# A change to a kernel

A Trainium2 kernel in Tile. Each change is traced through the code before it is run; then its result is given, and at the end why.

## The inputs

From the reference program:

~~~python
D_MODEL = 1024
BATCH = 1
SEQ = 1024
DEPTH = 2
DEC_BATCH = 1
DEC_SEQ = 64
PAST_LEN = 512
CHUNK = 64
N_MIXERS = 2
N_ATTN_LAYERS = (DEPTH + 1) // 2
N_SSM_LAYERS = DEPTH // 2
N_HEADS = 16
N_KV_HEADS = 4
HEAD_DIM = D_MODEL // N_HEADS
Q_PER_KV = N_HEADS // N_KV_HEADS
QKV_DIM = (N_HEADS + 2 * N_KV_HEADS) * HEAD_DIM
ROT_DIM = HEAD_DIM // 4
ROPE_THETA = 500000.0
WINDOW = 128
BAND_CHUNKS = WINDOW // CHUNK
GROUP_SIZE = 16
N_GROUPS = D_MODEL // GROUP_SIZE
STATE_DIM = 64
D_FF = 2816
CONV_WIDTH = 3
NORM_EPS = 1e-6
NEG_INF = -1e30
kernel_name = 'swa_sink_s5_convffn_stream_step'
_drawn_inputs = setup_inputs
def setup_inputs(seed: int = 0) -> dict:
    key = jax.random.key(seed)
    ks = iter(jax.random.split(key, 40))
    f32 = jnp.float32
    def nrm(shape, scale=1.0):
        return jax.random.normal(next(ks), shape, f32) * scale
    na, ns = N_ATTN_LAYERS, N_SSM_LAYERS
    win_rows = min(WINDOW, PAST_LEN)
    lam_im = jnp.pi * jnp.arange(STATE_DIM, dtype=f32)[None, None, :] + nrm((ns, N_GROUPS, STATE_DIM), 0.01)
    return {
        'x_prompt': nrm((BATCH, SEQ, D_MODEL)),
        'x_sample': nrm((DEC_BATCH, DEC_SEQ, D_MODEL)),
        'cache_k': nrm((na, DEC_BATCH, win_rows, N_KV_HEADS, HEAD_DIM)),
        'cache_v': nrm((na, DEC_BATCH, win_rows, N_KV_HEADS, HEAD_DIM)),
        'state_ssm_re': nrm((ns, DEC_BATCH, N_GROUPS, STATE_DIM), 0.5),
        'state_ssm_im': nrm((ns, DEC_BATCH, N_GROUPS, STATE_DIM), 0.5),
        'cache_conv': nrm((DEPTH, DEC_BATCH, CONV_WIDTH - 1, 2 * D_FF)),
        'g_pre_mix': 1.0 + nrm((DEPTH, D_MODEL), 0.05),
        'g_post_mix': 1.0 + nrm((DEPTH, D_MODEL), 0.05),
        'g_pre_ffn': 1.0 + nrm((DEPTH, D_MODEL), 0.05),
        'g_post_ffn': 1.0 + nrm((DEPTH, D_MODEL), 0.05),
        'w_qkv': nrm((na, D_MODEL, QKV_DIM), D_MODEL ** -0.5),
        'b_qkv': nrm((na, QKV_DIM), 0.02),
        'attn_sinks': nrm((na, N_HEADS), 0.5),
        'w_o': nrm((na, D_MODEL, D_MODEL), D_MODEL ** -0.5),
        'b_o': nrm((na, D_MODEL), 0.02),
        'ssm_lam_re': -0.5 + nrm((ns, N_GROUPS, STATE_DIM), 0.01),
        'ssm_lam_im': lam_im,
        'ssm_log_dt': jax.random.uniform(next(ks), (ns, N_GROUPS), f32, math.log(1e-3), math.log(1e-1)),
        'ssm_b_re': nrm((ns, N_GROUPS, STATE_DIM, GROUP_SIZE), (2 * GROUP_SIZE) ** -0.5),
        'ssm_b_im': nrm((ns, N_GROUPS, STATE_DIM, GROUP_SIZE), (2 * GROUP_SIZE) ** -0.5),
        'ssm_c_re': nrm((ns, N_GROUPS, GROUP_SIZE, STATE_DIM), (2 * STATE_DIM) ** -0.5),
        'ssm_c_im': nrm((ns, N_GROUPS, GROUP_SIZE, STATE_DIM), (2 * STATE_DIM) ** -0.5),
        'ssm_d': nrm((ns, D_MODEL)),
        'w_glu': nrm((ns, D_MODEL, 2 * D_MODEL), D_MODEL ** -0.5),
        'b_glu': nrm((ns, 2 * D_MODEL), 0.02),
        'w_up': nrm((DEPTH, D_MODEL, 2 * D_FF), D_MODEL ** -0.5),
        'conv_w': nrm((DEPTH, CONV_WIDTH, 2 * D_FF), CONV_WIDTH ** -0.5),
        'conv_b': nrm((DEPTH, 2 * D_FF), 0.02),
        'w_down': nrm((DEPTH, D_FF, D_MODEL), D_FF ** -0.5),
    }
def setup_inputs(seed=0):
    import zlib
    import numpy as np
    out = dict(_drawn_inputs(seed))
    spreads = {}
    factors = {'attn_sinks': 8.0, 'ssm_lam_re': 15.91, 'b_glu': 3.101}
    for name, (base, spread) in spreads.items():
        noise = np.random.default_rng([zlib.crc32(name.encode()), seed]).standard_normal(out[name].shape)
        drawn = base * np.exp(spread * noise) if base else spread * noise
        out[name] = jnp.asarray(drawn.astype(out[name].dtype))
    for name, factor in factors.items():
        out[name] = (out[name] * factor).astype(out[name].dtype)
    return out
~~~

## The kernel

This version passes the check below. Parts that the changes do not touch are left out, as marked.

~~~python
import math
from contextlib import ExitStack, contextmanager
import concourse.bass as bass
import concourse.tile as tile
from concourse import mybir
from concourse._compat import with_exitstack
F32 = mybir.dt.float32
F32R = mybir.dt.float32r
I32 = mybir.dt.int32
AF = mybir.ActivationFunctionType
ALU = mybir.AluOpType
AX = mybir.AxisListType
P = 128
D = 1024
KD = 8
SEQ, DEC, PAST = 1024, 64, 512
T = SEQ + DEC
BLK = [(0, 384), (384, 384), (768, 320)]
DFF = 2816
KF = DFF // P
MAGIC = 0x5F3759DF
AHEAD = 2
LOW = 1500
NC_ = 137
OBC, OCC, OTB = 128, 256, 384
PRM = 660
HALVES = ((slice(0, 64), slice(64, 128)), (slice(64, 128), slice(0, 64)))
class Core:
    def __init__(self, ctx, tc, a):
        self.ctx, self.tc, self.nc, self.a = ctx, tc, tc.nc, a
        nc = self.nc
        pool = lambda n, **k: ctx.enter_context(tc.tile_pool(name=n, bufs=1, **k))
        self.ready, self.wsrc = [], [("w_qk", 8), ("w_qk", 9), ("w_v", 0), ("w_v", 1)] + [("w_qk", m) for m in range(KD)]
        self.wsrc += [("w_o", m) for m in range(KD)]
        for i in range(2):
            for c in range(KF // 2 + 1):
                if c < KF // 2:
                    self.wsrc += [("w_up", i, m + e) for m in (2 * c, 2 * c + 1) for e in (0, KF)]
                if c > 0:
                    self.wsrc += [("w_down", i, 2 * c - 2 + e) for e in range(2)]
            if i == 0:
                self.wsrc.append(None)
                self.wsrc += [("w_glu", m + e) for m in range(KD) for e in (0, KD)]
        self.const = pool("const")
        self.wts = pool("wts")
        self.blk = pool("blk")
        self.yp = pool("yp")
        self.tmp = pool("tmp")
        self.small = pool("small")
        self.ps = pool("ps", space=bass.MemoryType.PSUM)
        self.dram = pool("dr", space=bass.MemoryType.DRAM)
        jp = self.col_minus_row()
        self.ident = self.const.tile([P, P], F32, name="ident")
        nc.vector.tensor_scalar(self.ident, jp, 0.0, None, op0=ALU.is_equal)
        self.ones = self.const.tile([P, 1], F32, name="ones")
        nc.vector.memset(self.ones, 1.0 / D)
        self.eps = self.const.tile([P, 1], F32, name="eps")
        nc.vector.memset(self.eps, 1e-6)
        pp = a["pp"]
        self.pp = self.const.tile([P, pp.shape[1]], F32, name="ppt")
        nc.gpsimd.dma_start(self.pp, pp)
        self.nsnk = self.const.tile([P, 8], F32, name="nsnk")
        nc.vector.tensor_scalar(self.nsnk, self.pp[:, PPO["snk"]:PPO["snk"] + 8], -1.0, None, op0=ALU.mult)
    def col_minus_row(self):
        jp = self.t4([P, P], "jp", I32)
        self.nc.gpsimd.iota(jp, pattern=[[1, P]], base=0, channel_multiplier=-1)
        return jp
    def bt(self, pool, b, name, dt=F32):
        n = BLK[b][1]
        if b < 2:
            return pool.tile([P, KD, n], dt, name=name, tag=pool.name + "A", bufs=4 if pool is self.blk else 2)
        return pool.tile([P, KD, n], dt, name=name, tag=pool.name + "B", bufs=2 if pool is self.blk else 1)
    def t4(self, shape, name, dt=F32):
        return self.tmp.tile(shape, dt, name=name, tag="t4", bufs=5)
    def big(self, shape, name, dt=F32R):
        return self.wts.tile(shape, dt, name=name, tag="big", bufs=6)
    @contextmanager
    def later(self, n):
        p = self.tc.cur_priority
        self.tc.cur_priority = p + n
        yield
        self.tc.cur_priority = p
    @contextmanager
    def boundary(self):
        with self.tc.tile_pool(name="bd", bufs=1) as self.bd:
            yield
    def n2(self, n, name):
        return self.bd.tile([P, 2, n], F32, name=name, bufs=2)
    def pt(self, shape, name):
        return self.prep.tile(shape, F32, name=name, tag="pt", bufs=2)
    def mm_ps(self, name="mm"):
        return self.ps.tile([P, 512], F32, name=name, tag="mm", bufs=6)
    def sm_ps(self, name, i):
        return self.ps.tile([P, 512], F32, name=name, tag=f"sm{i}", bufs=1)
    @staticmethod
    def staged(units, lag=1):
        live = []
        for u in units + [None] * 8:
            if u is not None:
                live.append(u)
            for v in list(reversed(live)):
                if next(v, StopIteration) is StopIteration:
                    live.remove(v)
    @staticmethod
    def tail_order(n, k):
        return [(m, b) for m in range(n - k) for b in range(3)] + [(m, b) for b in range(3) for m in range(n - k, n)]
    def unit(self, src):
        self.load_ahead(1 + AHEAD)
        x, w = self.ready.pop(0)
        assert x is src or x == src, "order of use"
        return w
    def load_ahead(self, n):
        while len(self.wsrc) and len(self.ready) < n and self.wsrc[0] is not None:
            x = self.wsrc.pop(0)
            self.ready.append((x, self.load_unit(x)))
    def load_unit(self, src):
        nc = self.nc
        ap = self.a[src[0]]
        for i in src[1:]:
            ap = ap[i]
        raw = self.wts.tile([P, D], F32, name="raw", bufs=2)
        nc.sync.dma_start(raw, ap)
        w = self.big([P, 2, D], "whl")
        nc.scalar.activation(w[:, 0], raw, AF.Copy)
        nc.vector.tensor_sub(w[:, 1], raw, w[:, 0].bitcast(F32))
        return w
    def mm3(self, out, w, sl, xh, xl, start, stop):
        nc = self.nc
        nc.tensor.matmul(out, w[:, 0, sl], xl, start=start, stop=False)
        nc.tensor.matmul(out, w[:, 0, sl], xh, start=False, stop=False)
        nc.tensor.matmul(out, w[:, 1, sl], xh, start=False, stop=stop)
    def rstd(self, src, n, tag, root, extra=False, bcast=True, slow=False):
        nc = self.nc
        adder = nc.gpsimd if slow else nc.vector
        acc = self.n2(n, tag)
        nc.scalar.activation(acc, src[:, 0:2], AF.Square)
        for q in range(1, 4):
            sq = self.n2(n, tag)
            nc.scalar.activation(sq, src[:, 2 * q:2 * q + 2], AF.Square)
            adder.tensor_add(acc, acc, sq)
        adder.tensor_add(acc[:, 0], acc[:, 0], acc[:, 1])
        cuts = [(c, min(c + P, n)) for c in range(0, n, P)] + ([(n - P, n)] if extra else [])
        pr = self.sm_ps("pr", int(tag == "sqb"))
        st = pr[:, 384:]
        for i, (c, e) in enumerate(cuts):
            nc.tensor.matmul(st[:e - c, i:i + 1], acc[:, 0, c:e], self.ones, start=True, stop=True)
        nt = len(cuts)
        v = self.small.tile([P, 4, 4], F32, name="nv" + tag, bufs=1 if tag == "sqa" else 3)
        x, hx, r, t = (v[:, i, :nt] for i in range(4))
        if root:
            k, w = n // P, n % P
            parts = [(slice(0, P), slice(0, k))]
            if w:
                nc.vector.memset(v, 1.0)
                parts += [(slice(0, w), slice(k, k + 1))] + ([(slice(0, P), slice(k + 1, nt))] if extra else [])
            for p, c in parts:
                nc.scalar.activation(x[p, c], st[:, :nt][p, c], AF.Sqrt, bias=self.eps[p])
                nc.vector.tensor_scalar(hx[p, c], st[:, :nt][p, c], 1e-6, -0.5, op0=ALU.add, op1=ALU.mult)
            nc.vector.reciprocal(r, x)
            self.refine(r, t, hx)
        else:
            self.inv_root(n, extra, nt, st, v, x, hx, r, t)
        for i, (c, e) in enumerate(cuts[:(n + P - 1) // P] if bcast else []):
            w = e - c
            nc.tensor.transpose(pr[:, c:e], r[:w, i:i + 1].to_broadcast([w, P]), self.ident[:w, :w])
        return pr, r
    def refine(self, r, t, hx):
        nc = self.nc
        nc.vector.tensor_mul(t, r, r)
        nc.vector.tensor_mul(t, t, hx)
        nc.vector.scalar_tensor_tensor(r, t, 1.5, r, op0=ALU.add, op1=ALU.mult)
    def inv_root(self, n, extra, nt, st, v, x, hx, r, t):
        nc = self.nc
        if n % P:
# ... lines 175 to 177 left out
            nc.vector.tensor_scalar(x[:n % P, k:k + 1], st[:n % P, k:k + 1], 1e-6, None, op0=ALU.add)
            if extra:
                nc.vector.tensor_scalar(x[:, k + 1:], st[:, k + 1:nt], 1e-6, None, op0=ALU.add)
        else:
            nc.vector.tensor_scalar(x, st[:, :nt], 1e-6, None, op0=ALU.add)
        ri = r.bitcast(I32)
        nc.vector.tensor_scalar(ri, x.bitcast(I32), 1, None, op0=ALU.logical_shift_right)
        nc.vector.tensor_scalar(hx, x, -0.5, None, op0=ALU.mult)
        nc.vector.tensor_scalar(ri, ri, -1.0, float(MAGIC), op0=ALU.mult, op1=ALU.add)
        for _ in range(3):
            self.refine(r, t, hx)
    def pre_norm(self, xt, b, g, rb, root=True, extra=False):
        nc = self.nc
        t0, n = BLK[b]
        hh, hl = self.bt(self.blk, b, "hh", F32R), self.bt(self.blk, b, "hl", F32R)
        for k in range(KD):
            gk = g[:, k:k + 1]
            nc.scalar.activation(hh[:, k], xt[:, k], AF.Copy, scale=gk)
            nc.vector.scalar_tensor_tensor(hl[:, k], xt[:, k], gk, hh[:, k].bitcast(F32), op0=ALU.mult, op1=ALU.subtract)
        pr, r = self.rstd(xt, n, "sqb", root, extra)
        nc.scalar.activation(rb[:, t0:t0 + n], pr[:, :n], AF.Copy)
        return hh, hl, r
    def post_norm(self, y, b, g, xsrc, root, roomy):
        nc = self.nc
        n = BLK[b][1]
        xs = []
        for q in range(0, 4, 2) if roomy else range(4):
            w = 4 if roomy else 2
            xl = self.big([P, w, n], "xl", F32) if roomy else self.n2(n, "xl")
            nc.sync.dma_start(xl, xsrc[:, 2 * q:2 * q + w])
            xs += [xl[:, i:i + 2] for i in range(0, w, 2)]
        pr, _ = self.rstd(y, n, "sqa", root)
        for q in range(4):
            for k in range(2 * q, 2 * q + 2):
                nc.vector.scalar_tensor_tensor(y[:, k], y[:, k], g[:, k:k + 1], pr[:, :n], op0=ALU.mult, op1=ALU.mult)
            (nc.vector if q % 2 else nc.gpsimd).tensor_add(y[:, 2 * q:2 * q + 2], y[:, 2 * q:2 * q + 2], xs[q])
    def ffn(self, i, h, rb, after, side=None):
        nc, tc, a = self.nc, self.tc, self.a
        off = PPO
        cw = lambda j, m: self.pp[:, off["cw"] + (i * 3 + j) * 44 + m:off["cw"] + (i * 3 + j) * 44 + m + 1]
        cb = lambda m: self.pp[:, off["cb"] + i * 44 + m:off["cb"] + i * 44 + m + 1]
        y = [None] * 3
        cst = self.small.tile([P, 44, 2, 2], F32, name="cst", bufs=1)
        def up_start(m):
            w = self.unit(("w_up", i, m))
            u = self.t4([P, T + 4], "u")
            nc.vector.memset(u[:, 0:2], 0.0)
            c0 = off["cc"] + (i * 44 + m) * 2
            nc.vector.tensor_copy(u[:, SEQ + 2:SEQ + 4], self.pp[:, c0:c0 + 2])
            return w, u
        def up_block(w, u, b):
            t0, n = BLK[b]
            ps = self.mm_ps()
            for k in range(KD):
                self.mm3(ps[:, :n], w, slice(k * P, (k + 1) * P), h[b][0][:, k], h[b][1][:, k], k == 0, k == KD - 1)
            np_ = min(n, SEQ - t0)
            nc.vector.tensor_mul(u[:, t0 + 2:t0 + 2 + np_], rb[:, t0:t0 + np_], ps[:, :np_])
            if np_ < n:
                nc.vector.tensor_mul(u[:, SEQ + 4:], rb[:, SEQ:], ps[:, np_:n])
        def up_tile(m):
            if m in first:
                w, u = first.pop(m)
            else:
                w, u = up_start(m)
                for b in range(3):
                    up_block(w, u, b)
            nc.vector.tensor_copy(cst[:, m], bass.AP(tensor=u.tensor, offset=u[:, SEQ:SEQ + 2].offset,
                                                     ap=[u.ap[0], [T + 2 - SEQ, 2], [1, 2]]))
            t = self.t4([P, T + 2], "t")
            nc.scalar.activation(t, u[:, 0:T + 2], AF.Identity, bias=cb(m), scale=cw(0, m))
            nc.vector.scalar_tensor_tensor(t, u[:, 1:T + 3], cw(1, m), t, op0=ALU.mult, op1=ALU.add)
            nc.vector.scalar_tensor_tensor(t, u[:, 2:T + 4], cw(2, m), t, op0=ALU.mult, op1=ALU.add)
            return t
        def g_tile(f):
            ta = up_tile(f)
            nc.scalar.activation(ta, ta, AF.Gelu_apprx_tanh)
            tb = up_tile(KF + f)
            nc.vector.tensor_mul(ta[:, :SEQ], ta[:, :SEQ], tb[:, :SEQ])
            nc.vector.tensor_mul(ta[:, SEQ + 2:], ta[:, SEQ + 2:], tb[:, SEQ + 2:])
            gp = self.big([P, 2, T], "g")
            for s, d, n in ((0, 0, SEQ), (SEQ + 2, SEQ, DEC)):
                nc.scalar.activation(gp[:, 0, d:d + n], ta[:, s:s + n], AF.Copy)
                nc.vector.tensor_sub(gp[:, 1, d:d + n], ta[:, s:s + n], gp[:, 0, d:d + n].bitcast(F32))
            return gp
        def down(c, gs, last):
            ws = [self.unit(("w_down", i, 2 * c + k)) for k in range(2)]
            def part(b):
                t0, n = BLK[b]
                if c == 0:
                    y[b] = self.bt(self.yp, b, "y")
                for m in range(KD):
                    ps = self.mm_ps()
                    for k in range(2):
                        self.mm3(ps[:, :n], ws[k], slice(m * P, (m + 1) * P), gs[k][:, 0, t0:t0 + n], gs[k][:, 1, t0:t0 + n],
                                 k == 0, k == 1)
                    if c == 0:
                        nc.scalar.activation(y[b][:, m], ps[:, :n], AF.Copy)
                    else:
                        nc.vector.tensor_add(y[b][:, m], y[b][:, m], ps[:, :n])
                if last:
                    after(b, y[b])
            for b in range(3):
                part(b)
        first = {m: up_start(m) for m in (0, KF, 1)}
        for b in range(3):
            for w, u in first.values():
                up_block(w, u, b)
        prev = None
        for c in range(KF // 2):
            gs = []
            f_ = 2 * c
            for k in range(2):
                gs.append(g_tile(2 * c + k))
                for _ in range(1 if f_ + k < 3 else 2):
                    if side is not None:
                        with self.later(LOW):
                            next(side, None)
            if prev is not None:
                down(c - 1, prev, False)
            prev = gs
        nc.gpsimd.dma_start(a["o_conv"][i], cst.rearrange("p m s j -> p (m s j)"))
        if side is not None:
            for _ in side:
                pass
            self.pms = [self.ssm_pm(q) for q in range(2)]
        with self.boundary():
            down(KF // 2 - 1, prev, True)
    def attention(self, h, rb, after):
        nc, tc, a = self.nc, self.tc, self.a
        off = PPO
        with tc.tile_pool(name="at", bufs=1) as ap:
            kT = ap.tile([P, 2, T + P], F32, name="kT")
            vt = ap.tile([P, 10, 2 * P], F32, name="vt")
            cs = self.big([P, 2, T], "cs", F32)
            bv = self.t4([P, 2 * P], "bv")
            nc.gpsimd.dma_start(cs, a["rope"])
            nc.gpsimd.dma_start(bv, a["b_v"].to_broadcast([P, 2 * P]))
            nc.gpsimd.dma_start(kT[:, :, T:], a["cache_k"])
            nc.gpsimd.dma_start(vt[:, 9], a["cache_v"])
            swap = [i + 8 if i < 8 else i - 8 if i < 16 else i for i in range(32)]
            q = [None] * 3
            def rope_tile(m, dst):
                w = self.unit(("w_qk", m))
                for b, (t0, n) in enumerate(BLK):
                    ps = self.mm_ps()
                    for k in range(KD):
                        self.mm3(ps[:, :n], w, slice(k * P, (k + 1) * P), h[b][0][:, k], h[b][1][:, k], k == 0, k == KD - 1)
                    x = self.t4([P, 2, n], "rx")
                    bc = off["bqkv"] + m
                    nc.vector.tensor_mul(x[:, 0], rb[:, t0:t0 + n], ps[:, :n])
                    nc.scalar.activation(x[:, 0], x[:, 0], AF.Identity, bias=self.pp[:, bc:bc + 1])
                    nc.vector.stream_shuffle(x[:, 1], x[:, 0], swap)
                    nc.gpsimd.tensor_mul(x[:, 1], x[:, 1], cs[:, 1, t0:t0 + n])
                    nc.vector.tensor_mul(x[:, 0], x[:, 0], cs[:, 0, t0:t0 + n])
                    nc.vector.tensor_add(dst(b), x[:, 0], x[:, 1])
            for p in range(2):
                rope_tile(8 + p, lambda b: kT[:, p, BLK[b][0]:BLK[b][0] + BLK[b][1]])
            wv = [self.unit(("w_v", i)) for i in range(2)]
            for tt in range(9):
                b = min(tt // 3, 2)
                o = tt * P - BLK[b][0] if tt < 8 else BLK[2][1] - P
                ps = self.mm_ps()
                for k in range(KD):
                    w, s = wv[k // 4], slice((k % 4) * 256, (k % 4) * 256 + 256)
                    hh, hl = h[b][0][:, k, o:o + P], h[b][1][:, k, o:o + P]
                    nc.tensor.matmul(ps[:, :256], hl, w[:, 0, s], start=k == 0, stop=False)
                    nc.tensor.matmul(ps[:, :256], hh, w[:, 0, s], start=False, stop=False)
                    nc.tensor.matmul(ps[:, :256], hh, w[:, 1, s], start=False, stop=k == KD - 1)
                i = tt - 3 * b if tt < 8 else 3
                nc.vector.scalar_tensor_tensor(vt[:, tt], ps[:, :256], h[b][2][:, i:i + 1], bv, op0=ALU.mult, op1=ALU.add)
            for p in range(2):
                nc.gpsimd.dma_start(a["o_kp"][:, p], kT[:, p, SEQ - P:SEQ])
                nc.gpsimd.dma_start(a["o_ks"][:, p, :64], kT[:, p, T + 64:])
                nc.gpsimd.dma_start(a["o_ks"][:, p, 64:], kT[:, p, SEQ:T])
            nc.gpsimd.dma_start(a["o_vp"], vt[:, 7])
            nc.gpsimd.dma_start(a["o_vs"][:64], vt[64:, 9])
            nc.gpsimd.dma_start(a["o_vs"][64:], vt[64:, 8])
            for b in range(3):
                q[b] = self.bt(self.yp, b, "q")
            for m in range(8):
                rope_tile(m, lambda b: q[b][:, m])
            oh = [None] * 3
            def scores(c, p):
                b = min(c // 6, 2)
                t0 = c * 64 - BLK[b][0]
                odd = c == 16 or c % 2 == 1
                nk = 64 * min(c + 1, 3) if c < 16 else 192
                k0 = max(c - 2, 0) * 64 if c < 16 else SEQ
                if c == 16:
                    tiles = [8, 9]
                elif odd:
                    tiles = [(c - 3) // 2, (c - 1) // 2]
                else:
                    tiles = [(c - 2) // 2, c // 2]
                first = 1 if c < 2 else 0
                qb = self.t4([P, 4, 2, 64], "qb")
                nc.gpsimd.memset(qb[:64, :, 1], 0.0)
                nc.gpsimd.memset(qb[64:, :, 0], 0.0)
                nc.vector.tensor_copy(qb[:64, :, 0], q[b][:64, p * 4:p * 4 + 4, t0:t0 + 64])
                nc.vector.tensor_copy(qb[64:, :, 1], q[b][64:, p * 4:p * 4 + 4, t0:t0 + 64])
                bg = self.big([P, 2, D], "ptT", F32)
                pt = bg[:, 0].rearrange("q (j e k) -> q j e k", j=4, e=4)
                tT = bg[:, 1].rearrange("k (i c) -> k i c", i=2)
                if odd:
                    if c != 1:
                        nc.gpsimd.memset(pt[:, :, 0], 0.0)
                    e0 = 4 - nk // 64
                else:
                    nc.gpsimd.memset(pt[:, :, 3], 0.0)
                    e0 = 3 - nk // 64
                s4 = self.small.tile([P, 5, 4], F32, name="s4", bufs=3)
                mx, nm, sm, es, rr = (s4[:, i] for i in range(5))
                sps = []
                for jj in range(2):
                    ps = self.mm_ps("sps")[:, :2 * nk].rearrange("q (j k) -> q j k", j=2)
                    for j in range(2):
                        nc.tensor.matmul(ps[:, j], qb[:, 2 * jj + j].rearrange("d a q -> d (a q)"), kT[:, p, k0:k0 + nk],
                                         start=True, stop=True)
                    nc.vector.tensor_reduce(mx[:, 2 * jj:2 * jj + 2], ps, axis=AX.X, op=ALU.max)
                    sps.append(ps)
                snk = self.pp[:, off["snk"] + p * 4:off["snk"] + p * 4 + 4]
                nc.vector.scalar_tensor_tensor(nm, mx, -0.125, self.nsnk[:, p * 4:p * 4 + 4], op0=ALU.mult, op1=ALU.min)
                nc.vector.tensor_add(es, snk, nm)
                for j in range(4):
                    nc.scalar.activation(pt[:, j, e0:e0 + nk // 64].rearrange("q e k -> q (e k)"), sps[j // 2][:, j % 2], AF.Exp,
                                         bias=nm[:, j:j + 1], scale=0.125, accum_out=sm[:, j:j + 1])
                nc.scalar.activation(es, es, AF.Exp)
                yield
                nc.vector.tensor_add(sm, sm, es)
                nc.vector.reciprocal(rr, sm)
                pv = pt[:, :, e0:e0 + nk // 64].rearrange("q j e k -> q j (e k)")
                nc.vector.tensor_mul(pv, pv, rr[:, :, None].to_broadcast([P, 4, nk]))
                for i in range(first, 2):
                    ps = self.mm_ps("tps")
                    for j in range(4):
                        nc.tensor.transpose(ps[:, j * P:(j + 1) * P], pt[:, j, 2 * i:2 * i + 2].rearrange("q e k -> q (e k)"),
                                            self.ident)
                    if i == 0:
                        nc.scalar.activation(tT[:, i], ps, AF.Copy)
                    else:
                        nc.vector.tensor_copy(tT[:, i], ps)
                yield
                po = self.sm_ps("po", p)
                for e in range(2):
                    for i in range(first, 2):
                        nc.tensor.matmul(po[64 * e:64 * e + 64, :256],
                                         vt[:, tiles[i], (2 * p + e) * 64:(2 * p + e) * 64 + 64],
                                         tT[:, i].rearrange("k (j a q) -> k a j q", j=4, a=2)[:, e], start=i == first, stop=i == 1)
                if oh[b] is None:
                    oh[b] = self.bt(self.blk, b, "oh", F32R), self.bt(self.blk, b, "ol", F32R)
                oo = [x[:, p * 4:p * 4 + 4, t0:t0 + 64] for x in oh[b]]
                pr = po[:, :256].rearrange("d (j q) -> d j q", j=4)
                nc.scalar.activation(oo[0], pr, AF.Copy)
                nc.vector.tensor_sub(oo[1], pr, oo[0].bitcast(F32))
            self.staged([scores(c, p) for c in range(17) for p in range(2)])
        y = [None] * 3
        ws = {}
        with self.boundary():
            for m, b in self.tail_order(KD, 5):
                t0, n = BLK[b]
                if m not in ws:
                    ws[m] = self.unit(("w_o", m))
                w = ws[m]
                if m == 0:
                    y[b] = self.bt(self.yp, b, "y")
                ps = self.mm_ps()
                for k in range(KD):
                    self.mm3(ps[:, :n], w, slice(k * P, (k + 1) * P), oh[b][0][:, k], oh[b][1][:, k], k == 0, k == KD - 1)
                nc.scalar.activation(y[b][:, m], ps[:, :n], AF.Identity, bias=self.pp[:, off["bo"] + m:off["bo"] + m + 1])
                if m == KD - 1:
                    after(b, y[b])
    def ssm_setup(self):
        nc, a = self.nc, self.a
        NG = 64
        self.prm = self.dram.tile([P, NG, PRM], F32, name="prm")
        self.kd = self.dram.tile([NG * 32, 15, 16], F32, name="kd")
        self.sd = self.dram.tile([P, NG, 2, 16], F32, name="sd")
        self.cf = self.const.tile([P, 5, NG], F32, name="cf")
        self.sg = self.const.tile([P, 2], F32, name="sg")
        nc.vector.memset(self.sg[:64, 0:1], -1.0)
        nc.vector.memset(self.sg[64:, 0:1], 1.0)
        nc.vector.memset(self.sg[:64, 1:2], 1.0)
        nc.vector.memset(self.sg[64:, 1:2], -1.0)
    def ssm_small(self):
        nc, a = self.nc, self.a
        V = nc.vector
        NG = 64
        ta = self.prep.tile([P, 4, 2, 138], F32, name="tab").rearrange("p a b c -> p (a b c)")[:, :12 * NG].rearrange("p (a g) -> p a g", a=12)
        tb = self.prep.tile([P, 4, P], F32, name="t2").rearrange("p a b -> p (a b)")[:, :4 * NG].rearrange("p (a g) -> p a g", a=4)
        pw = [self.pt([P, NG, 16], f"pw{i}") for i in range(2)]
        nc.sync.dma_start(ta[:, 0:3], a["s_lam"])
        lr, li = ta[:, 0], ta[:, 1]
        T1, T2, T3, T4_ = (tb[:, i] for i in range(4))
        ts = lambda o, i, s1, o1, s2=None, o2=None: V.tensor_scalar(o, i, s1, s2, op0=o1, **({"op1": o2} if o2 is not None else {}))
        MUL, ADD, SUB = ALU.mult, ALU.add, ALU.subtract
        def exp(out, x):
            big = 12582912.0 + 127.0
            ts(T1, x, 1.4426950408889634, MUL, big, ADD)
            ts(T2, T1, big, SUB)
            V.scalar_tensor_tensor(T3, T2, -0.693145751953125, x, op0=MUL, op1=ADD)
            V.scalar_tensor_tensor(T3, T2, -1.42860677e-6, T3, op0=MUL, op1=ADD)
            V.tensor_scalar(T1.bitcast(I32), T1.bitcast(I32), 23, None, op0=ALU.logical_shift_left)
            ts(T2, T3, 1.0 / 40320, MUL)
            for k in range(7, 0, -1):
                V.scalar_tensor_tensor(T2, T2, 1.0 / math.factorial(k), T3, op0=ADD, op1=MUL)
            V.scalar_tensor_tensor(out, T2, 1.0, T1, op0=ADD, op1=MUL)
        dt, mag, ang, sn, cs = (ta[:, 3 + i] for i in range(5))
        exp(dt, ta[:, 2])
        V.tensor_mul(T4_, lr, dt)
# ... lines 487 to 507 left out
        pr, pi = pw
# ... lines 509 to 553 left out
    def ssm_chunk(self, q):
        nc, a = self.nc, self.a
        G, V = nc.gpsimd, nc.vector
# ... lines 557 to 563 left out
        bc = self.prep.tile([P, 4, 144], F32, name="bc", bufs=1)
        pw = self.prep.tile([P, 4, 2, 16], F32, name="pw")
# ... lines 566 to 571 left out
        t2 = self.prep.tile([P, 4, P], F32, name="t2")
# ... lines 573 to 584 left out
        pp = self.pt([P, 4, P], "pp")
# ... lines 586 to 595 left out
        kt = self.prep.tile([P, P + 16], F32, name="kt")
# ... lines 597 to 616 left out
        tab = self.prep.tile([P, 4, 2, 138], F32, name="tab")
# ... lines 618 to 634 left out
    def ssm_toeplitz(self, q):
        nc = self.nc
        tl, tp = self.pt([P, 8, P], "tl"), self.pt([P, 8, P], "tp")
        kd = self.kd
        for s in range(8):
            src = bass.AP(tensor=kd.tensor, offset=kd[8 * q * 32:8 * q * 32 + 1, 7 - s].offset, ap=[[240, 16], [7680, 8], [1, P]])
            dst = tl.rearrange("(j s) g f -> j s g f", s=8)[:, s]
            nc.sync.dma_start(dst, src)
        nc.scalar.activation(tp.rearrange("p g (i t) -> p g i t", i=16), tl.rearrange("p g (t i) -> p g i t", i=16), AF.Copy)
        nc.sync.dma_start(self.prm[:, 8 * q:8 * q + 8, 0:P], tp)
    def ssm_prep(self):
        self.prep_ctx = self.tc.tile_pool(name="prep", bufs=1)
# ... lines 647 to 657 left out
    def ssm_bounce(self, xt, b, g):
        nc = self.nc
        t0, n = BLK[b]
        segs = [(0, n, 48 * b)] if b < 2 else [(0, 256, 96), (256, 320, 129)]
        if b == 0:
            self.hd = self.dram.tile([D, 8, NC_], F32, name="hd")
            self.xs = [self.blk.tile([P, 2, 8, NC_], F32, name="xs", tag="blkA", bufs=4) for _ in range(4)]
            for t in self.xs:
                nc.gpsimd.memset(t[:, :, :, 128:129], 0.0)
        for q in range(4):
# ... lines 668 to 672 left out
            if b == 2:
                nc.sync.dma_start(self.hd[2 * q * P:2 * q * P + 2 * P].rearrange("(k p) s c -> p k (s c)", p=P),
                                  self.xs[q].rearrange("p k s c -> p k (s c)"))
    def ssm_norm(self, xt, b):
        nc = self.nc
        n = BLK[b][1]
        ps, r = self.rstd(xt, n, "sqb", True, bcast=False, slow=b < 2)
# ... lines 680 to 701 left out
    def ssm_load(self, q):
        nc = self.nc
        u = self.yp.tile([P, 16, NC_], F32, name="U", tag="ypB" if q == 2 else "ypA", bufs=1 if q == 2 else 2)
        for k in range(2):
            uk = u[:, 8 * k:8 * k + 8]
            nc.sync.dma_start(uk, self.hd[(2 * q + k) * P:(2 * q + k) * P + P].rearrange("(g j) s c -> (j s) g c", j=16))
            nc.vector.tensor_mul(uk, uk, self.rs[:, None, :].to_broadcast([P, 8, NC_]))
        return u
    def ssm_pm(self, q):
        pool, tag, n = (self.blk, "blkB", 2) if q < 2 else (self.wts, "big", 6)
        pm = pool.tile([P, 2, PRM], F32, name="pm", tag=tag, bufs=n)
        self.nc.sync.dma_start(pm, self.prm[:, 2 * q:2 * q + 2])
        return pm
    def ssm(self, after):
        nc, tc, a = self.nc, self.tc, self.a
        off = PPO
        yd = self.dram.tile([D, 8, NC_], F32, name="yd")
        zh, zl = [None] * 3, [None] * 3
        with tc.tile_pool(name="ss", bufs=1) as sp:
# ... lines 721 to 723 left out
            U = lambda g: us[g // 16][:, g % 16]
            h0 = sp.tile([P, 64], F32, name="h0")
            nc.gpsimd.dma_start(h0, a["s_h0"])
            fin = sp.tile([P, 2, 64, 2], F32, name="fin")
            ys = [None]
            def batch(q):
# ... lines 730 to 740 left out
                wk = sp.tile([P, 2, 274], F32, name="wk", bufs=3)
# ... lines 742 to 747 left out
                gt = sp.tile([P, 3, 2, 138], F32, name="gt", bufs=3)
# ... lines 749 to 786 left out
            fo = sp.tile([P, P], F32, name="fo")
# ... lines 788 to 791 left out
        with self.boundary():
            for m, b in self.tail_order(KD, 2):
# ... lines 794 to 800 left out
                for ps, w in ((pb, wb), (pa, wa)):
                    for k in range(KD):
                        self.mm3(ps[:, :n], w, slice(k * P, (k + 1) * P), zh[b][:, k], zl[b][:, k], k == 0, k == KD - 1)
                sg = self.t4([P, n], "sg")
                bg = off["bglu"] + m
                nc.scalar.activation(sg, pb[:, :n], AF.Sigmoid, bias=self.pp[:, bg + 8:bg + 9])
                nc.vector.scalar_tensor_tensor(y[b][:, m], pa[:, :n], self.pp[:, bg:bg + 1], sg, op0=ALU.add, op1=ALU.mult)
                if m == KD - 1:
                    after(b, y[b])
PPO = {}
def pp_layout():
    o = 0
    for n, w in (("g", 64), ("snk", 8), ("bqkv", 10), ("bo", 8), ("bglu", 16), ("cw", 2 * 3 * 44), ("cb", 88), ("cc", 176)):
        PPO[n] = o
        o += w
    return o
PPW = pp_layout()
def host_inputs(z):
    import numpy as np
    f = lambda v: np.asarray(v)
    col = lambda v: np.ascontiguousarray(v.reshape(-1, P).T)
    x = np.concatenate([f(z["x_prompt"])[0], f(z["x_sample"])[0]], 0)
    out = {"x": np.ascontiguousarray(x.T.reshape(KD, P, T).transpose(1, 0, 2))}
    g = [col(f(z[n])[i]) for i in range(2) for n in ("g_pre_mix", "g_post_mix", "g_pre_ffn", "g_post_ffn")]
    cc = f(z["cache_conv"])[:, 0]
# ... lines 826 to 828 left out
    parts = g + [np.repeat(snk, 64, axis=0), col(f(z["b_qkv"])[0][qk]), col(f(z["b_o"])[0]), col(f(z["b_glu"])[0]),
                 col(f(z["conv_w"]).reshape(-1)), col(f(z["conv_b"]).reshape(-1)),
                 np.ascontiguousarray(cc.reshape(2, 2, 44, P).transpose(3, 0, 2, 1)).reshape(P, -1)]
    out["pp"] = np.concatenate(parts, 1)
    out["w_up"] = np.ascontiguousarray(f(z["w_up"]).reshape(2, KD, P, 44, P).transpose(0, 3, 2, 1, 4)).reshape(2, 44, P, D)
    out["w_down"] = f(z["w_down"]).reshape(2, KF, P, D)
    unit = lambda w: np.ascontiguousarray(w.reshape(KD, P, -1, P).transpose(2, 1, 0, 3)).reshape(-1, P, D)
    wq = f(z["w_qkv"])[0]
    out["w_qk"] = unit(wq[:, qk])
    out["w_v"] = np.ascontiguousarray(wq[:, 1280:].reshape(2, 4, P, 256).transpose(0, 2, 1, 3)).reshape(2, P, D)
    out["w_o"] = unit(f(z["w_o"])[0][qc])
    out["b_v"] = f(z["b_qkv"])[:, 1280:]
    out["cache_k"] = np.ascontiguousarray(f(z["cache_k"])[0, 0].reshape(P, 2, P).transpose(2, 1, 0))
# ... lines 842 to 849 left out
    rope[:, 8:16, 1] = np.sin(ang)
    dup = lambda v: np.concatenate([v, v], 0)
    lam = [dup(f(z[n])[0].T) for n in ("ssm_lam_re", "ssm_lam_im")] + [np.broadcast_to(f(z["ssm_log_dt"]), (P, 64))]
    out["s_lam"] = np.ascontiguousarray(np.stack(lam, 1))
    br, bi = (f(z[n])[0].transpose(1, 0, 2) for n in ("ssm_b_re", "ssm_b_im"))
    cr, ci = (f(z[n])[0].transpose(2, 0, 1) for n in ("ssm_c_re", "ssm_c_im"))
    st = lambda u, v: np.concatenate([u, v], 0)
    dd = np.broadcast_to(f(z["ssm_d"]).reshape(1, 64, 16), (P, 64, 16))
    out["s_bc"] = np.ascontiguousarray(np.concatenate([st(br, bi), st(bi, br), st(cr, ci), st(ci, cr), dd], 2))
    out["s_h0"] = np.ascontiguousarray(np.concatenate([f(z["state_ssm_re"])[0, 0].T, f(z["state_ssm_im"])[0, 0].T], 0))
    out["w_glu"] = unit(f(z["w_glu"])[0])
    out["rope"] = rope.reshape(P, 2, T)
    return out
OUTS = {"o_y": (P, KD, T), "o_conv": (2, P, 176), "o_kp": (P, 2, P), "o_ks": (P, 2, P), "o_vp": (P, 256), "o_vs": (P, 256), "o_st": (P, P)}
def build(tc, a):
    nc = tc.nc
    with ExitStack() as ctx:
        c = Core(ctx, tc, a)
        g = lambda j: c.pp[:, PPO["g"] + j * 8:PPO["g"] + j * 8 + 8]
        cols = lambda v: [v[:, :, t0:t0 + n] for t0, n in BLK]
        xin = cols(a["x"])
        xd = [c.dram.tile([P, KD, T], F32, name=f"x{i}") for i in range(3)]
        h = []
        rb = c.t4([P, T], "rb")
        with c.boundary():
            for b in range(3):
                xt = c.bt(c.yp, b, "y")
                for q in range(4):
                    nc.gpsimd.dma_start(xt[:, 2 * q:2 * q + 2], xin[b][:, 2 * q:2 * q + 2])
                h.append(c.pre_norm(xt, b, g(0), rb, extra=b == 2))
        c.ssm_setup()
        def then(post, xs, xo, pre):
            nxt = [None] * 3
            rb, ys = [], []
            def f(b, y):
                c.post_norm(y, b, g(post), xs[b], post != 5, post in (3, 7))
                ys.append(y)
                if pre == 4:
                    c.ssm_bounce(y, b, g(pre))
                    c.ssm_norm(y, b)
                    if b == 2:
                        c.spill = lambda: nc.sync.dma_start(xo[2], ys[2])
                        return
                nc.sync.dma_start(xo[b], y)
                if pre not in (None, 4) and b:
                    second(b - 1)
                    if b == 2:
                        second(2)
            def second(b):
                if b == 0:
                    rb.append(c.t4([P, T], "rb"))
                nxt[b] = c.pre_norm(ys[b], b, g(pre), rb[0], pre != 6)
            return f, nxt, rb
        f, n1, r1 = then(1, xin, cols(xd[0]), 2)
        c.attention(h, rb, f)
        f, _, _ = then(3, cols(xd[0]), cols(xd[1]), 4)
        c.ffn(0, n1, r1[0], f, c.ssm_prep())
        f, n2, r2 = then(5, cols(xd[1]), cols(xd[2]), 6)
        c.ssm(f)
        f, _, _ = then(7, cols(xd[2]), cols(a["o_y"]), None)
        c.ffn(1, n2, r2[0], f)
def kernel(**inputs):
    import numpy as np
    import concourse.bacc as _bacc
    from concourse.bass_utils import run_bass_kernel_spmd as _run
    arr = host_inputs(inputs)
    nc = _bacc.Bacc("TRN2", target_bir_lowering=False, num_devices=1)
    a = {k: nc.dram_tensor("in_" + k, v.shape, F32, kind="ExternalInput").ap() for k, v in arr.items()}
    for k, s in OUTS.items():
        a[k] = nc.dram_tensor("out_" + k, s, F32, kind="ExternalOutput").ap()
    with tile.TileContext(nc, schedule_with_timeline_sim=True) as tc:
        build(tc, a)
    r = _run(nc, [{"in_" + k: v for k, v in arr.items()}], core_ids=[0]).results[0]
    y = np.ascontiguousarray(r["out_o_y"].transpose(1, 0, 2).reshape(D, T).T)
    kk = lambda n: np.ascontiguousarray(r[n].transpose(2, 1, 0)).reshape(1, 1, P, 4, 64)
    vv = lambda n: r[n].reshape(1, 1, P, 4, 64)
    st = lambda h, j: np.ascontiguousarray(r["out_o_st"].reshape(2, 64, 64, 2)[h, :, :, j].T)[None, None]
    cv = r["out_o_conv"].reshape(2, P, 44, 2, 2).transpose(3, 0, 4, 2, 1).reshape(2, 2, 1, 2, 5632)
    return (y[None, :SEQ], y[None, SEQ:], kk("out_o_kp"), vv("out_o_vp"), kk("out_o_ks"), vv("out_o_vs"),
            st(0, 0), st(1, 0), st(0, 1), st(1, 1), cv[0], cv[1])
~~~

## The check

Each version is built for the chip and then run in the instruction-level simulator with its race detector on. The run must end, and the outputs must be finite and agree with the reference within bounds. A version can fail by a data race, a semaphore race, a deadlock, NaN or inf, wrong values, a read of memory that it has not written, or a refusal by the build. The simulator fills memory that was never written with NaN and refuses most reads of bytes that still belong to an earlier tile. Tile gives a tile its slot at its first write; tiles of one tag take their slots in the order in which the code first writes them, while other ready work may be reordered; a deadlock over slots is found when the kernel is built.

## Change 1, to the kernel above

~~~diff
--- before.py
+++ after.py
@@ -93,7 +93,7 @@
     def sm_ps(self, name, i):
         return self.ps.tile([P, 512], F32, name=name, tag=f"sm{i}", bufs=1)
     @staticmethod
-    def staged(units, lag=1):
+    def staged(units, side=None):
         live = []
         for u in units + [None] * 8:
             if u is not None:
@@ -101,6 +101,8 @@
             for v in list(reversed(live)):
                 if next(v, StopIteration) is StopIteration:
                     live.remove(v)
+            if side is not None:
+                next(side, None)
     @staticmethod
     def tail_order(n, k):
         return [(m, b) for m in range(n - k) for b in range(3)] + [(m, b) for b in range(3) for m in range(n - k, n)]
@@ -318,18 +320,21 @@
             q = [None] * 3
             def rope_tile(m, dst):
                 w = self.unit(("w_qk", m))
-                for b, (t0, n) in enumerate(BLK):
-                    ps = self.mm_ps()
-                    for k in range(KD):
-                        self.mm3(ps[:, :n], w, slice(k * P, (k + 1) * P), h[b][0][:, k], h[b][1][:, k], k == 0, k == KD - 1)
-                    x = self.t4([P, 2, n], "rx")
-                    bc = off["bqkv"] + m
-                    nc.vector.tensor_mul(x[:, 0], rb[:, t0:t0 + n], ps[:, :n])
-                    nc.scalar.activation(x[:, 0], x[:, 0], AF.Identity, bias=self.pp[:, bc:bc + 1])
-                    nc.vector.stream_shuffle(x[:, 1], x[:, 0], swap)
-                    nc.gpsimd.tensor_mul(x[:, 1], x[:, 1], cs[:, 1, t0:t0 + n])
-                    nc.vector.tensor_mul(x[:, 0], x[:, 0], cs[:, 0, t0:t0 + n])
-                    nc.vector.tensor_add(dst(b), x[:, 0], x[:, 1])
+                for b in range(3):
+                    rope_block(w, m, b, dst)
+            def rope_block(w, m, b, dst):
+                t0, n = BLK[b]
+                ps = self.mm_ps()
+                for k in range(KD):
+                    self.mm3(ps[:, :n], w, slice(k * P, (k + 1) * P), h[b][0][:, k], h[b][1][:, k], k == 0, k == KD - 1)
+                x = self.t4([P, 2, n], "rx")
+                bc = off["bqkv"] + m
+                nc.vector.tensor_mul(x[:, 0], rb[:, t0:t0 + n], ps[:, :n])
+                nc.scalar.activation(x[:, 0], x[:, 0], AF.Identity, bias=self.pp[:, bc:bc + 1])
+                nc.vector.stream_shuffle(x[:, 1], x[:, 0], swap)
+                nc.gpsimd.tensor_mul(x[:, 1], x[:, 1], cs[:, 1, t0:t0 + n])
+                nc.vector.tensor_mul(x[:, 0], x[:, 0], cs[:, 0, t0:t0 + n])
+                nc.vector.tensor_add(dst(b), x[:, 0], x[:, 1])
             for p in range(2):
                 rope_tile(8 + p, lambda b: kT[:, p, BLK[b][0]:BLK[b][0] + BLK[b][1]])
             wv = [self.unit(("w_v", i)) for i in range(2)]
@@ -354,8 +359,14 @@
             nc.gpsimd.dma_start(a["o_vs"][64:], vt[64:, 8])
             for b in range(3):
                 q[b] = self.bt(self.yp, b, "q")
-            for m in range(8):
+            for m in range(4):
                 rope_tile(m, lambda b: q[b][:, m])
+            def rest():
+                for m in range(4, 8):
+                    w = self.unit(("w_qk", m))
+                    for b in range(3):
+                        rope_block(w, m, b, lambda b: q[b][:, m])
+                        yield
             oh = [None] * 3
             def scores(c, p):
                 b = min(c // 6, 2)
@@ -373,8 +384,8 @@
                 qb = self.t4([P, 4, 2, 64], "qb")
                 nc.gpsimd.memset(qb[:64, :, 1], 0.0)
                 nc.gpsimd.memset(qb[64:, :, 0], 0.0)
-                nc.vector.tensor_copy(qb[:64, :, 0], q[b][:64, p * 4:p * 4 + 4, t0:t0 + 64])
-                nc.vector.tensor_copy(qb[64:, :, 1], q[b][64:, p * 4:p * 4 + 4, t0:t0 + 64])
+                nc.gpsimd.tensor_copy(qb[:64, :, 0], q[b][:64, p * 4:p * 4 + 4, t0:t0 + 64])
+                nc.gpsimd.tensor_copy(qb[64:, :, 1], q[b][64:, p * 4:p * 4 + 4, t0:t0 + 64])
                 bg = self.big([P, 2, D], "ptT", F32)
                 pt = bg[:, 0].rearrange("q (j e k) -> q j e k", j=4, e=4)
                 tT = bg[:, 1].rearrange("k (i c) -> k i c", i=2)
@@ -406,7 +417,8 @@
                 nc.vector.tensor_add(sm, sm, es)
                 nc.vector.reciprocal(rr, sm)
                 pv = pt[:, :, e0:e0 + nk // 64].rearrange("q j e k -> q j (e k)")
-                nc.vector.tensor_mul(pv, pv, rr[:, :, None].to_broadcast([P, 4, nk]))
+                for j in range(4):
+                    nc.vector.tensor_scalar(pv[:, j], pv[:, j], rr[:, j:j + 1], None, op0=ALU.mult)
                 for i in range(first, 2):
                     ps = self.mm_ps("tps")
                     for j in range(4):
@@ -429,7 +441,7 @@
                 pr = po[:, :256].rearrange("d (j q) -> d j q", j=4)
                 nc.scalar.activation(oo[0], pr, AF.Copy)
                 nc.vector.tensor_sub(oo[1], pr, oo[0].bitcast(F32))
-            self.staged([scores(c, p) for c in range(17) for p in range(2)])
+            self.staged([scores(c, p) for p in range(2) for c in range(17)], rest())
         y = [None] * 3
         ws = {}
         with self.boundary():
~~~

### Trace

1. The hunks in order.
 - `staged(units, side=None)`: after every trip one `next(side, None)`. The old `lag` was unused.
 - `rope_tile` is split into `rope_block(w, m, b, dst)`. It touches tag "mm", t4 tile "rx", `h[b]`, `rb` and `cs`.
 - The Q loop becomes `range(4)`. The generator `rest()` does m = 4..7 with a yield per block, and takes weights from tag "big".
 - The `qb` copies move from `nc.vector` to `nc.gpsimd` (SBUF to SBUF).
 - The normalising `tensor_mul` becomes four `tensor_scalar` calls with `rr[:, j:j + 1]`.
 - The units change from c outer, p inner to p outer, c inner, and `rest()` is the side.

2. Does every block of `q` have a writer before its reader in code order? `scores(c, 0)` reads `q[b][:, 0:4]`, written by m = 0..3 before `staged`. `scores(c, 1)` reads `q[b][:, 4:8]`. `rest()` has 4*3 = 12 blocks, at the ends of trips 0..11. Unit 17, the first with p = 1, starts in trip 17, so all 12 blocks come first. In the lambda, `m` is the generator's local and `dst(b)` is called at once, so the indices hold.

3. Weight order: the attention list is w_qk 8, 9, w_v 0, 1, w_qk 0..7, then w_o. `rest()` asks for 4, 5, 6, 7, and w_o is asked for after `staged`. The assertion `x is src or x == src` holds.

4. Operands: `qb` and `q` are SBUF tiles, so GpSimd may read and write them; the PSUM rule is not met here. The memset and the copy on one half of `qb` cover disjoint columns. `tensor_scalar` takes a [P, 1] fp32 scalar from `s4`. `rr` is indexed by j, the same head as `pv[:, j]`, so the value equals that of the old broadcast multiply. The reciprocal-to-scalar dependence runs through tile `s4`, where Tile places the semaphores.

5. Output slots: `oh[b]` comes from `self.bt(self.blk, b, "oh", F32R)`, tag "blkA" with 4 buffers for b < 2. `pre_norm` put `hh, hl` of b = 0 and of b = 1 there, which fills all 4. Who reads them last? Before the change it was rope tile m = 7, written ahead of all scores. Now it is `rest()` with m = 7: b = 0 in trip 9 and b = 1 in trip 10. The first write of `oh[0]` is `nc.scalar.activation(oo[0], pr, AF.Copy)` of unit 0, in trip 2. A tile's release depends on all its accessors, so this write can run only after the m = 7, b = 0 matmuls of trip 9. That is a delay, and a deadlock only if trip 9 in turn needs it.

6. What stays held while `oo[0]` of unit 0 waits? Its source `po` is `self.sm_ps("po", p)`, tag "sm0", bufs=1. Units 0..16 now all have p = 0, so all of them use "sm0". Unit 1's `po` matmuls (trip 3) need that bank and wait. They read `tT`, the second half of unit 1's `bg`, so bg1 keeps its "big" slot. The same holds for bg2, bg3 and later. Only bg0 is released, since po0's matmuls can run.

7. Tag "big", bufs=6, in order of first write. `unit` calls `load_ahead(3)` and then pops, so unit(m=3) has loaded w5, unit(4) loads w6, unit(5) loads w7 and unit(6) loads w_o 0.
 - Before `staged`: `cs`, w4, w5 live once w3 is done.
 - Trip 0: bg0, then w6. Live: cs, w4, w5, bg0, w6 (5).
 - Trip 1: bg1. Live 6.
 - Trip 2: bg2 needs one slot, and bg0 gives it after po0. Rope m=4, b=2 closes w4.
 - Trip 3: bg3 takes w4's slot. Live: cs, w5, w6, bg1, bg2, bg3 (6). Then `unit(("w_qk", 5))` loads w7.
 `cs` is read by every `rope_block`, so it lives to trip 11. bg1..bg3 are stuck by step 6. w6 is first used in trip 6. The only slot that w7 can get is that of w5, whose last reader is rope m=5, b=2, in trip 5.

8. Can rope m=5, b=2 run? Its `ps` is a tile of tag "mm". `reversed(live)` runs the newest unit first, so trip 5 writes, in code: sps of unit 5, stage 2 of unit 4 (`tps` tiles), stage 3 of unit 3, then the rope block. Tiles of one tag are first written in code order, so rope's `ps` comes after the `tps` of unit 4. The first write of that `tps` is `nc.tensor.transpose(... pt[:, j, 2 * i:2 * i + 2] ...)`, which reads bg4. bg4 follows w7 in the order of tag "big" (trip 4 after trip 3).
 The chain: w7 waits for w5's release, that waits for rope m=5 b=2, that waits for tps of unit 4, that waits for bg4, and bg4 waits behind w7. It closes on itself.

9. Could another slot break the ring? It would take a release of bg1, thus of "sm0", thus a slot for `oh[0]`, thus m = 7's matmuls. Those need w7 itself. Even if w5 were free for w7, bg4 would need w6, whose readers are in trips 6..8 behind tps of units 5..7, which need bg5 and on. Six slots cannot hold cs, the waiting weights and bg1..bg8. Reordering of ready work does not help, because each link is a slot, the order of first writes in a tag, or a data dependence.

10. Remaining places: tag "t4" has 5 slots with `rb` held; `qb` is freed by the score matmuls, so it is not the first block. After `staged` nothing is altered. The left-out lines belong to `inv_root`, the SSM part and host preparation and do not enter this ring.

11. Weighing: values, indices and engine legality hold. The fault is a cycle over slots: the `oh[0]` tile waits for `h[0]`, which later side blocks still read, while "sm0" and the six "big" slots fill with units behind it. It is set by tag order and counts and so does not depend on timing. The forecast is a deadlock found while the kernel is built.

Verdict before the run: it deadlocks (chance of passing: 4 in 100).

### Result

The version deadlocked.

~~~text
DeadlockException: Deadlock detected!
Tile raw_1884 (needed by I-1885, InstDMACopy from kernel.py::124) is waiting for a slot of tag 'raw' (without tag= or offset=, a tile's tag is its name) of pool 'wts' (bufs=2); all of that tag's slots are held by raw_1392, raw_1637.
Tile oh_1310 (needed by I-1312, InstActivation from kernel.py::442) is waiting for a slot of tag 'blkA' of pool 'blk' (bufs=4); all of that tag's slots are held by hh_102, hh_152, hl_103, hl_153.
Tile po_1387 (needed by I-1388, InstMatmult from kernel.py::435) is waiting for a slot of tag 'sm0' of pool 'ps' (bufs=1); all of that tag's slots are held by po_1307.
Tile whl_1394 (needed by I-1395, InstActivation from kernel.py::126) is waiting for a slot of tag 'big' of pool 'wts' (bufs=6); all of that tag's slots are held by cs_268, ptT_1211, ptT_1277, ptT_1351, whl_1047, whl_1171.
If the tiles on a line above must be live at the same time, raise bufs= for their tag or give some of them another tag.
  line 932, in kernel: with tile.TileContext(nc, schedule_with_timeline_sim=True) as tc:
~~~

## Trying a fix

Steps 5 to 8 found this: oh_1310 waits on hh_102 and hl_103 of block 0, po_1387 on po_1307, and whl_1394 (w7) on cs_268, three ptT tiles, whl_1047 and whl_1171. Block 0 needs all its projections before staged; reloading weights 4..7 avoids holding four "big" slots.

~~~diff
--- before.py
+++ after.py
@@ -32,5 +32,5 @@
         pool = lambda n, **k: ctx.enter_context(tc.tile_pool(name=n, bufs=1, **k))
         self.ready, self.wsrc = [], [("w_qk", 8), ("w_qk", 9), ("w_v", 0), ("w_v", 1)] + [("w_qk", m) for m in range(KD)]
-        self.wsrc += [("w_o", m) for m in range(KD)]
+        self.wsrc += [("w_qk", m) for m in range(4, KD)] + [("w_o", m) for m in range(KD)]
         for i in range(2):
             for c in range(KF // 2 + 1):
@@ -362,8 +362,10 @@
             for m in range(4):
                 rope_tile(m, lambda b: q[b][:, m])
+            for m in range(4, 8):
+                rope_block(self.unit(("w_qk", m)), m, 0, lambda b: q[b][:, m])
             def rest():
                 for m in range(4, 8):
                     w = self.unit(("w_qk", m))
-                    for b in range(3):
+                    for b in (1, 2):
                         rope_block(w, m, b, lambda b: q[b][:, m])
                         yield
~~~

Block 0 of h is now last read before staged, so oh[0] gets its slots in trip 2. The eight side blocks end in trip 7, ahead of oh[1] in trip 8 and oh[2] in trip 14. Tag "big" stays full: bg3, bg5 and bg7 each wait for the po matmuls of two units before, which need none of them. The repeated weights match the order assertion, and no pool grows. The remaining risk is that tight count. Chance of passing: 87 in 100.

The patched version passed the check.

The run confirms that the patched version builds and agrees with the reference; it was not run on a chip. The patch cures the fault for the check. It gives up overlap for the four block 0 projections and loads four weights twice. "Block 0 needs all its projections before staged" is too strong: the side steps of trips 0 and 1 also come before the first write of `oh[0]` in trip 2, and a later read of `h[0]` only delays that write unless the read in turn needs something that waits behind it. No run tested one hunk alone.

## Why change 1 failed

The deciding rules are that tiles of one tag are first written in code order, which the check's text states, and that a slot is released only after the last accessor of its tile, as step 5 says. Before the change all eight Q tiles were written ahead of `staged`, so `h` had its last reader in code before any score and the `oh` tiles always found slots in "blkA" and "blkB".

On a chip. The build stops while the instructions are being ordered, so no program exists and nothing reaches a chip.

The trace in hindsight. Steps 5 to 9 decided it and hold. The raw_1884 line, likely the second w_o load in trip 9, is downstream of the same ring. The patched version keeps `side`, `rest()`, the order with p outermost, the GpSimd `qb` copies and the four `tensor_scalar` calls of step 4, and it passes, so none of these is a fault by itself for the check. What the patch moved was the last read of `h[0]`, to ahead of `staged`, and with it those of `h[1]` and `h[2]`, to trips 6 and 7. No step rested on left-out lines; the m = 7 dependence is printed.

To carry over. When work is moved from before a loop to side steps inside it, find the last reader of each tile whose tag the loop's outputs reuse. Then count the single-buffer and shared-tag slots that units hold while they wait for that reader.
